# A change to a kernel

A Trainium2 kernel in raw Bass for eight cores. Each change is traced through the code before it is run; then its result is given, and at the end why.

## The inputs

From the reference program:

~~~python
D_MODEL = 1024
BATCH = 1
SEQ = 1024
DEPTH = 1
CHUNK = 64
NORM_EPS = 1e-6
NEG_INF = -1e30
SWA_HEADS = 8
SWA_KV_HEADS = 2
SWA_HEAD_DIM = 64
SWA_WINDOW = 128
SWA_WINDOW_CHUNKS = SWA_WINDOW // CHUNK
DIFF_HEADS = 4
DIFF_HEAD_DIM = 64
DIFF_Q_BLOCK = 128
A_Q = SWA_HEADS * SWA_HEAD_DIM
A_KV = SWA_KV_HEADS * SWA_HEAD_DIM
B_QK = DIFF_HEADS * 2 * DIFF_HEAD_DIM
B_V = DIFF_HEADS * 2 * DIFF_HEAD_DIM
N_BRANCHES = 2
GATE_W = N_BRANCHES * D_MODEL
SPLIT_WIDTHS = (A_Q, A_KV, A_KV, B_QK, B_QK, B_V, GATE_W)
IN_WIDTH = sum(SPLIT_WIDTHS)
PEER_HEADS = 8
PEER_N_KEYS = 128
PEER_EXPERTS = PEER_N_KEYS * PEER_N_KEYS
PEER_QUERY_DIM = 256
PEER_HALF = PEER_QUERY_DIM // 2
PEER_TOPK = 16
PEER_TOKEN_BLOCK = 128
kernel_name = "hybrid_swa_sink_diffattn_peer_block"
_drawn_inputs = setup_inputs
def setup_inputs(seed: int = 0) -> dict:
    key = jax.random.key(seed)
    ks = jax.random.split(key, 18)
    D = D_MODEL
    nrm = lambda k, shape, s: jax.random.normal(k, shape, jnp.float32) * s
    return {
        "x": nrm(ks[0], (BATCH, SEQ, D), 1.0),
        "norm_mix_g": 1.0 + nrm(ks[1], (DEPTH, D), 0.02),
        "w_in": nrm(ks[2], (DEPTH, D, IN_WIDTH), D ** -0.5),
        "gate_bias": nrm(ks[3], (DEPTH, GATE_W), 0.1),
        "sinks": nrm(ks[4], (DEPTH, SWA_HEADS), 0.5),
        "diff_lambda": nrm(ks[5], (DEPTH, 4, DIFF_HEAD_DIM), 0.1),
        "diff_subln_g": 1.0 + nrm(ks[6], (DEPTH, 2 * DIFF_HEAD_DIM), 0.02),
        "w_up_a": nrm(ks[7], (DEPTH, A_Q, D), A_Q ** -0.5),
        "w_up_b": nrm(ks[8], (DEPTH, B_V, D), B_V ** -0.5),
        "w_out": nrm(ks[9], (DEPTH, D, D), D ** -0.5),
        "norm_ffn_g": 1.0 + nrm(ks[10], (DEPTH, D), 0.02),
        "peer_wq": nrm(ks[11], (DEPTH, D, PEER_HEADS * PEER_QUERY_DIM), D ** -0.5),
        "peer_subkeys": nrm(ks[12], (DEPTH, PEER_HEADS, 2, PEER_N_KEYS, PEER_HALF), PEER_HALF ** -0.5),
        "peer_u": nrm(ks[13], (DEPTH, PEER_EXPERTS, D), D ** -0.5),
        "peer_v": nrm(ks[14], (DEPTH, PEER_EXPERTS, D), PEER_HEADS ** -0.5),
        "norm_final_g": 1.0 + nrm(ks[15], (D,), 0.02),
    }
def setup_inputs(seed=0):
    import zlib
    import numpy as np
    out = dict(_drawn_inputs(seed))
    spreads = {}
    factors = {'sinks': 6.239, 'diff_subln_g': 3.192, 'norm_final_g': 8.196, 'norm_ffn_g': 3.649}
    for name, (base, spread) in spreads.items():
        noise = np.random.default_rng([zlib.crc32(name.encode()), seed]).standard_normal(out[name].shape)
        drawn = base * np.exp(spread * noise) if base else spread * noise
        out[name] = __import__('jax').numpy.asarray(drawn.astype(out[name].dtype))
    for name, factor in factors.items():
        out[name] = (out[name] * factor).astype(out[name].dtype)
    return out
~~~

## The kernel

This version passes the check below. Parts that the changes do not touch are left out, as marked.

~~~python
import numpy as np
import concourse.bass as bass
from concourse import mybir
from concourse.alu_op_type import AluOpType as ALU
F32 = mybir.dt.float32
F32R = mybir.dt.float32r
U32 = mybir.dt.uint32
ACT = mybir.ActivationFunctionType
AX = mybir.AxisListType
CORES = 8
P = 128
D = 1024
T = 1024
KT = D // P
SLOTS = T // P
WC = 256
CHUNK, HD = 64, 64
EPS = 1e-6
LAMBDA_INIT = 0.2
SWA_HEADS, DIFF_HEADS = 8, 4
QA, KA, VA, QB, KB, VB, GL = 0, 512, 640, 768, 1280, 1792, 2304
PH, NK, TOPK = 8, 128, 16
EXPERTS = NK * NK
PICKS = PH * TOPK
SHORT = TOPK // 2
CANDS = TOPK + (TOPK - 1) * SHORT
LOWEST = -3.0e38
CHUNKS = ([("K", 0), ("K", 1), ("Q", 0), ("Q", 1), ("Q", 2), ("Q", 3), ("SW", 0), ("V", 0), ("V", 1)]
          + [("G", c) for c in range(8)] + [("U", c) for c in range(4)] + [("O", c) for c in range(4)]
          + [("W", h) for h in range(PH)])
NUMBER = {c: n for n, c in enumerate(CHUNKS)}
SPLIT = [n for n, (kind, _) in enumerate(CHUNKS) if kind != "W"]
HIGH_KB = [64, 72, 80, 88, 96, 104]
RAW_KB = [144, 168, 180, 152, 160, 40, 32, 24, 16, 8, 48, 56, 136]
RAW = [0, 1, 2, 3, 0, 4, 1, 2, 0, 1, 5, 6, 7, 8, 9, 2, 0, 3, 1, 4, 10, 11, 5, 6, 7, 12, 8, 9, 2, 0, 10, 11, 5]
KEY_ORDER = [2, 0, 1, 3, 6, 7, 4, 5]
V_ORDER = list(range(SLOTS))[::-1]
def column_and_half(n):
    kind, c = CHUNKS[n]
    return (c % 2, c // 2) if kind == "O" else (c // 2, c % 2)
def high_slot(n):
    return n % len(HIGH_KB)
def before_high(n):
    before = [m for m in SPLIT if m < n and high_slot(m) == high_slot(n)]
    return before[-1] if before else None
def raw_slot(n):
    return RAW[n]
def raw_loads(n):
    return 16 * sum(raw_slot(m) == raw_slot(n) for m in range(n + 1))
HALF = KT // 2
WIDE = 2 * WC
NEAR = SLOTS // 2
X_PIECES = ([(0, 0, NEAR), (0, NEAR, SLOTS), (1, 0, NEAR), (1, NEAR, SLOTS)]
            + [(k, 0, SLOTS) for k in range(2, KT)])
FIRST_PIECES = [(0, 1), (1, 2), (2, 4)]
def x_piece(k, s):
    return max(i for i, (at_k, s0, _) in enumerate(X_PIECES) if at_k == k and s0 <= s)
FOURS = PICKS // 4 - 3
_sizes = [4] * FOURS + [2, 2] + [1] * (PICKS - 4 * FOURS - 4)
GROUPS = [(sum(_sizes[:i]), sum(_sizes[:i + 1])) for i in range(len(_sizes))]
GROUP_OF = [i for i, (a, b) in enumerate(GROUPS) for _ in range(a, b)]
ROW_KB = [64, 72, 80, 88, 96, 104, 152, 160, 168, 128, 136, 24, 16, 8]
ROWS, NEW_ROWS = len(ROW_KB), 13
DIAGS = 4
FRONT = [
    ("slab", 0), ("first_high", 0), ("first_low", 0), ("slab", 1), ("first_high", 1), ("first_low", 1), ("slab", 2), ("slab", 3),
    ("first_high", 2), ("first_low", 2), ("slab", 4), ("slab", 5), ("split", 1)]
FRONT += [("slab", _p) for _p in range(6, len(X_PIECES))]
FRONT += [("first_keys",)] + [("key_slice", _k) for _k in range(1, KT)]
FRONT += [("square", _s) for _s in range(SLOTS)]
FRONT += [
    ("rstd",), ("split", 2), ("key_keep", 0), ("key_keep", 1), ("split", 3), ("query", 0), ("split", 4), ("query", 1), ("split", 5),
    ("query", 2), ("key_out", 2), ("key_out", 0), ("key_out", 1), ("query_out", 0), ("split", 6), ("query", 3), ("key_high", 2),
    ("key_high", 0), ("key_high", 1), ("key_out", 3), ("key_out", 6), ("key_out", 7), ("key_out", 4), ("key_out", 5), ("split", 7),
    ("query_out", 1), ("swa_kv", 0), ("key_high", 3), ("swa_kv", 1), ("split", 8), ("lambda", 0), ("lambda", 1), ("turn_q", 0), ("turn_q", 1),
    ("swa_kv_out",), ("query_split",), ("key_high", 6), ("key_high", 7), ("key_high", 4), ("key_high", 5), ("key_low", 0), ("key_low", 1),
    ("value", 7, 0), ("turn_k",), ("value", 7, 1), ("swa_scores",), ("value_out", 7), ("swa_softmax",), ("key_low", 2), ("key_low", 3),
    ("value", 6, 0), ("value", 6, 1), ("scores", 0), ("value_out", 6), ("value", 5, 0), ("swa_turn", 0), ("swa_turn", 1), ("swa_turn", 2), ("swa_turn", 3),
    ("value", 5, 1), ("swa_recip",), ("swa_values",), ("softmax", 0), ("value_out", 5), ("key_low", 4), ("key_low", 5), ("value", 4, 0), ("scores", 1),
    ("split", 9), ("value", 4, 1), ("value_out", 4), ("turn_w", 0, 0), ("turn_w", 0, 1), ("softmax", 1), ("key_low", 6), ("key_low", 7),
    ("value", 3, 0), ("scores", 2), ("split", 10), ("value", 3, 1), ("value_out", 3), ("turn_w", 1, 0), ("turn_w", 1, 1), ("softmax", 2),
    ("value", 2, 0), ("scores", 3), ("value", 2, 1), ("value_out", 2), ("split", 11), ("turn_w", 2, 0), ("turn_w", 2, 1), ("softmax", 3),
    ("value", 1, 0), ("value", 1, 1), ("value_out", 1), ("split", 12), ("value", 0, 0), ("turn_w", 3, 0), ("turn_w", 3, 1), ("value", 0, 1),
    ("split", 13), ("value_out", 0), ("gate", 0), ("attend", 0), ("attend", 1), ("split", 14), ("gate", 1), ("attend", 2), ("attend", 3),
    ("split", 15), ("gate_out", 0), ("turn_o", 0), ("gate", 2), ("split", 16), ("low_o", 0), ("gate", 3), ("head_norm",), ("gate_out", 1),
    ("split", 17), ("gate", 4), ("turn_o", 1), ("low_o", 1), ("split", 18), ("gate", 5), ("gate_out", 2), ("split", 19), ("gate", 6),
    ("split", 20), ("sigmoid", 0), ("sigmoid", 1), ("gate", 7), ("gate_out", 3), ("split", 21), ("up", 0), ("sigmoid", 2), ("sigmoid", 3), ("up", 1),
    ("merge", 0), ("merge", 1), ("split", 22), ("up", 2), ("turn_m", 0), ("turn_m", 1), ("low_m", 0), ("low_m", 1), ("up", 3),
    ("merge", 2), ("merge", 3), ("out", 0, None, 0, 4), ("split", 23), ("turn_m", 2), ("turn_m", 3), ("low_m", 2),
    ("low_m", 3), ("out", 1, 0, 0, 4), ("out", 1, 1, 0, 4), ("split", 24), ("out", 2, None, 0, 4), ("residual", 0), ("residual", 1),
    ("out", 3, 0, 0, 4), ("turn_x2", 0), ("residual", 2), ("turn_x2", 1), ("out", 3, 1, 0, 4), ("turn_x2", 2), ("residual", 3), ("query2_first", 0, 4),
    ("turn_x2", 3), ("query2_first", 4, 6),
    ("query2_first", 6, KT), ("query2", 0), ("key_scores", 0), ("norm2", 0), ("query2", 1), ("dots_x",), ("keys", 0),
    ("sums", 0), ("picks", 0), ("norm2", 1)]
# ... lines 95 to 98 left out
BACK = []
# ... lines 100 to 114 left out
def used_wait(eng, sems, n):
    kind, c = CHUNKS[n]
    sem, value = {"V": (("v_near", 1), ("v_sum", SLOTS))[c if kind == "V" else 0], "Q": ("q_sum", c + 1), "SW": ("swa_kv_sum", 1), "K": (("k_near", 1), ("k_sum", SLOTS))[c if kind == "K" else 0],
                  "G": ("gate_sum", c + 1), "U": ("up_sum", c + 1), "O": ("out_sum", (1, 2, 3, 5)[c % 4]),
                  "W": ("q2_sum", c + 1)}[kind]
    eng.wait_ge(sems[sem], value)
def f32(ap):
    return ap.bitcast(F32)
def rep(ap, axis, n):
    ap = ap.unsqueeze(axis)
    return ap.broadcast_to([n if a == axis else c for a, c in enumerate(ap.shape)])
def wide(t, k, cols=slice(None)):
    return t[:, 2 * k:2 * k + 2, :].rearrange("p i c -> p (i c)")[:, cols]
def three_pass(nc, out, ah, al, bh, bl, first, last):
    nc.tensor.matmul(out, ah, bh, start=first, stop=False)
    nc.tensor.matmul(out, ah, bl, start=False, stop=False)
    return nc.tensor.matmul(out, al, bh, start=False, stop=last)
def build_program(nc):
    def dram(name, shape, kind="ExternalInput"):
        return nc.dram_tensor(name, shape, F32, kind=kind).ap()
# ... lines 135 to 151 left out
    def at(name, kb, shape, dtype=F32):
        return nc.alloc_sbuf_tensor_at(name, shape, dtype, offset=16512 + int(kb * 1024))
    bank = nc.alloc_psum_tensor("banks", [P, 8, 512], F32)
# ... lines 155 to 197 left out
    q2T = [at(f"q2T{u}", 192 + u, [P, 2, P]) for u in range(2)]
# ... lines 199 to 204 left out
    expert, gate_w, hidden, act, act_w = (
        at(n, kb, [P, PICKS], U32 if n == "expert" else F32)
        for n, kb in (("expert", 199), ("gate_w", 199.5), ("hidden", 200), ("act", 200.5), ("act_w", 201)))
    top = at("top", 201.5, [P, 2, TOPK])
    top_i = at("top_index", 201.625, [P, 2, TOPK], U32)
    top_f = at("top_index_f", 201.75, [P, 2, TOPK])
# ... lines 211 to 219 left out
    expert_f = at("expert_f", 202.5625, [P, TOPK])
# ... lines 221 to 237 left out
    rs_turned = at("rstd_turned", 197.625, [P, 32])
    g_mix = at("mix_gain", 207.71875, [P, KT])
    S = {}
    def sem(*names):
        for n in names:
            S[n] = nc.alloc_semaphore(n)
    x_in = [nc.alloc_semaphore(f"x_in{s}") for s in range(SLOTS)]
    w_in = [nc.alloc_semaphore(f"w_in{s}") for s in range(len(RAW_KB))]
    xT_in = [nc.alloc_semaphore(f"x_turned_in{p}") for p in range(len(X_PIECES))]
    row_in = [nc.alloc_semaphore(f"row_in{s}") for s in range(ROWS)]
    sem("ident_in", "gain_in", "first_in", "second_in", "small_in", "swa_tab_in", "gate_bias_in", "subkeys_in", "x_own_in", "gain_ffn_in", "diff_tab_in",
        "gain_final_in", "rstd_kept", "rstd_k_in", "last_v_in", "stored", "eps_set",
        "sumsq", "std", "x_hi", "k_kept", "first_hi", "w_hi", "v_out", "q_out", "qT_out", "swa_kv_out", "kT_swa_out", "lam_exp", "swa_exped",
        "swa_t_out",
        "k_hi", "q_hi", "exped", "t_out", "head_std", "sig_done", "oT_out", "mT_hi", "x1_squared", "std2", "x_ps", "x2T_out",
        "q2T_out", "keys_out",
        "best_exped", "gelued", "diag_made", "std3",
        "dve", "slopes_set", "rstd", "rstd_turned", "k_scaled", "k_out", "q_lo", "x_lo", "first_lo", "w_lo", "lam_sum", "swa_masked", "o_swa", "masked", "weighed", "o_out",
        "head_squared", "o_ready", "oT_lo", "gate_added", "merged", "mT_lo", "x1_added", "x1_summed", "x1_gained", "rstd2", "best_in", "picked",
        "dotted", "act_weighed", "acc_summed", "normed",
        "k_near", "v_near", "v_sum", "q_sum", "q_turned", "swa_kv_sum", "k_turned", "swa_scored", "swa_turned", "swa_valued", "k_sum", "scored",
        "turned", "valued", "gate_sum", "o_turned", "up_sum", "m_turned", "out_sum", "x2_turned", "q2_sum",
        "key_scored", "half_added", "added")
    x_ps = bank[:, 0:2, :].rearrange("p b c -> p (b c)")
    with nc.Block() as block:
        @block.sync
        def _(eng):
            def load(n):
                before = [m for m in range(n) if raw_slot(m) == raw_slot(n)]
                if before:
                    used_wait(eng, S, before[-1])
                eng.dma_start(raw[raw_slot(n)][:, :, :], weights[n]).then_inc(w_in[raw_slot(n)], 16)
            def load_x(s):
                eng.dma_start(x_raw[s][:, :], x_rows[s]).then_inc(x_in[s], 16)
            def load_xT(p):
                k, s0, s1 = X_PIECES[p]
                eng.dma_start(xk[k][:, s0:s1, :], x_turned[k][:, s0:s1, :]).then_inc(xT_in[p], 16)
            load_xT(0)
            eng.dma_start(g_mix[:, :], mix_gain).then_inc(S["gain_in"], 16)
            for (k0, k1), came, pieces in zip(FIRST_PIECES, (S["first_in"], S["second_in"], w_in[0]), ((1,), (2, 3), (4, 5))):
                eng.dma_start(raw[0][:, 2 * k0:2 * k1, :], weights[0][:, 2 * k0:2 * k1, :]).then_inc(came, 16)
                for p in pieces:
                    load_xT(p)
            load(1)
            for p in range(6, len(X_PIECES)):
                load_xT(p)
            for s in range(6):
                load_x(s)
            eng.dma_start(ident, ident_d).then_inc(S["ident_in"], 16)
            for s in range(6, SLOTS):
                eng.wait_ge(S["x_lo"], x_piece(s - 6, SLOTS - 1) + 1)
                load_x(s)
            for n in range(2, 5):
                load(n)
            eng.wait_ge(S["sumsq"], 2)
            load(5)
            eng.dma_start(iota[:, :], iota_d).then_inc(S["small_in"], 16)
            eng.dma_start(sink[:, :], sinks.partition_broadcast(P)).then_inc(S["small_in"], 16)
            eng.dma_start(lam_in[:, :, :], diff_lambda.partition_broadcast(P)).then_inc(S["small_in"], 16)
            eng.dma_start(g_sub[:, :], subln_g.partition_broadcast(P)).then_inc(S["small_in"], 16)
            for n in range(NUMBER["SW", 0], NUMBER["G", 0]):
                load(n)
            eng.wait_ge(S["sumsq"], SLOTS)
            eng.dma_start(swa_tab[:, :], swa_bias).then_inc(S["swa_tab_in"], 16)
            eng.dma_start(diff_tab[:, :], diff_bias).then_inc(S["diff_tab_in"], 16)
            load(NUMBER["G", 0])
            eng.wait_ge(S["k_scaled"], 2 * DIFF_HEADS)
            eng.dma_start(x_own[:, :], x_rows[0]).then_inc(S["x_own_in"], 16)
            for n in range(NUMBER["G", 1], NUMBER["G", 3]):
                eng.wait_ge(S["v_sum"], n - NUMBER["G", 1] + 3)
                load(n)
            eng.wait_ge(S["scored"], 2)
            for b in range(2):
                eng.dma_start(bias[b][:, :], gate_bias[b * D:(b + 1) * D].partition_broadcast(P)).then_inc(S["gate_bias_in"], 16)
            eng.wait_ge(S["v_sum"], 5)
            load(NUMBER["G", 3])
            eng.wait_ge(S["masked"], DIFF_HEADS)
            eng.dma_start(gain_ffn[:, :], gains["norm_ffn_g"].partition_broadcast(P)).then_inc(S["gain_ffn_in"], 16)
            eng.dma_start(gain_final[:, :], gains["norm_final_g"].partition_broadcast(P)).then_inc(S["gain_final_in"], 16)
            eng.wait_ge(S["v_sum"], 6)
            load(NUMBER["G", 4])
            eng.wait_ge(S["turned"], 6)
            load(NUMBER["U", 0])
            eng.wait_ge(S["v_sum"], 7)
            for n in range(NUMBER["G", 5], NUMBER["U", 0]):
                load(n)
            eng.wait_ge(S["turned"], 8)
            load(NUMBER["U", 2])
            load(NUMBER["U", 1])
# ... lines 327 to 341 left out
        def _(eng):
# ... lines 343 to 347 left out
            for j in range(PICKS):
                if j < 2:
                    eng.wait_ge(S["picked"], j + 1)
                elif j == SHORT or j % TOPK == 0:
                    eng.wait_ge(S["picked"], j // TOPK + 3)
                if ROW_KB[j % ROWS] == RAW_KB[raw_slot(NUMBER["W", 1])] and j < ROWS:
                    used_wait(eng, S, NUMBER["W", 1])
                if j == NEW_ROWS:
                    used_wait(eng, S, len(CHUNKS) - 1)
                if j >= ROWS:
                    eng.wait_ge(S["added"], j - ROWS + 1)
                if j == PICKS - 1:
                    eng.wait_ge(S["picked"], PH + 3)
                if j < PICKS - 1:
                    eng.indirect_dma_start(rows[j % ROWS][:, :], None, experts,
                                           bass.IndirectOffsetOnAxis(expert[:, j:j + 1], 0)).then_inc(row_in[j % ROWS], 16)
                else:
                    for i, came in enumerate((row_in[j % ROWS], S["last_v_in"])):
# ... lines 366 to 369 left out
        def _(eng):
            def two(t, s, k):
                return t[:, s, 0, k, :], t[:, s, 1, k, :]
            def turn(pairs):
                for dst, src in pairs:
                    last = nc.tensor.transpose(dst, src, ident)
                return last
            def half_product(to, left, n, start, stop, cols=slice(None), k0=0, k1=HALF):
                u, r, first = high_slot(n), raw_slot(n), HALF * column_and_half(n)[1]
                for k in range(k0, k1):
                    last = three_pass(nc, to, left[0](first + k), left[1](first + k), wide(wh[u], k, cols),
                                      wide(wl[r], k, cols), start and k == k0, stop and k == k1 - 1)
                return last
            def x_tile(s):
                return [lambda k, i=i: xT[:, s, i, k, :] for i in range(2)]
            def key_bank(h, half):
                return bank[:, 2 * h + half, :].rearrange("p (s t) -> p s t", s=NEAR)
            def query2(h, i, to, k0, k1):
                n = NUMBER["W", h]
                eng.wait_ge(w_in[raw_slot(n)], raw_loads(n))
                for k in range(k0, k1):
                    last = nc.tensor.matmul(to, raw[raw_slot(n)][:, k, i * P:(i + 1) * P], x2T[:, k, :], start=k == 0,
                                            stop=k == KT - 1)
                return last
            for step, *a in FRONT + BACK:
# ... lines 395 to 408 left out
                elif step == "key_slice":
# ... lines 410 to 417 left out
                    for i, (h, half) in enumerate(order if k < KT - 1 else sorted(order)):
                        t, w = slice(NEAR * half, NEAR * half + NEAR), slice(h * P, (h + 1) * P)
                        if i == 0 or k < KT - 1:
                            eng.wait_ge(S["x_lo"], x_piece(k, NEAR * half if k < KT - 1 else SLOTS - 1) + 1)
                        last = three_pass(nc, key_bank(h, half), high[:, w], low[:, w], xT[:, t, 0, k, :], xT[:, t, 1, k, :], False,
                                          k == KT - 1)
# ... lines 424 to 441 left out
                elif step == "query":
# ... lines 443 to 445 left out
                    if c % 2 == 0:
                        eng.wait_ge(S["k_kept"], c // 2 + 1)
                    half_product(bank[:, c // 2, :], x_tile(0), n, c % 2 == 0, c % 2 == 1).then_inc(S["q_sum"], 1)
                elif step == "turn_q":
                    c = a[0]
# ... lines 451 to 509 left out
                elif step == "turn_w":
# ... lines 511 to 516 left out
                    turn([(bank[:, 6 + r, i * P:(i + 1) * P], s_diff[h % 2][:, 0, (4 * r + i) * P:(4 * r + i + 1) * P])
                          for i in range(4)]).then_inc(S["turned"], 1)
                elif step == "attend":
                    h = a[0]
# ... lines 521 to 568 left out
                elif step == "out":
# ... lines 570 to 573 left out
                    eng.wait_ge(S["w_lo"], SPLIT.index(n) + 1)
                    eng.wait_ge(S["mT_lo"], 2 * late + k1 // 2)
                    if column == 0:
                        half_product(bank[:, 0, :], merged_t, n, late == 0, late == 1).then_inc(S["out_sum"], 1)
# ... lines 578 to 582 left out
                        if part or late:
                            last.then_inc(S["out_sum"], 1)
                elif step == "turn_x2":
                    c = a[0]
                    eng.wait_ge(S["x1_gained"], c + 1)
                    if c >= 2:
                        eng.wait_ge(S["x2T_out"], c - 1)
                    else:
                        eng.wait_ge(S["mT_lo"], 4)
                    turn([(bank[:, 6 + c % 2, i * P:(i + 1) * P], x1g[:, (2 * c + i) * P:(2 * c + i + 1) * P])
                          for i in range(2)]).then_inc(S["x2_turned"], 1)
                elif step == "query2_first":
                    k0, k1 = a
                    eng.wait_ge(S["x2T_out"], k1 // 2)
                    eng.wait_ge(S["gate_added"], 4)
                    last = [query2(0, i, bank[:, 4 + i, 0:P], k0, k1) for i in range(2)][-1]
                    if k1 == KT:
                        last.then_inc(S["q2_sum"], 1)
                elif step == "query2":
                    h = a[0]
                    if h:
                        if h == 1:
                            eng.wait_ge(S["x2T_out"], 4)
                        else:
                            eng.wait_ge(S["q2T_out"], h - 1)
                        for i in range(2):
                            last = query2(h, i, bank[:, 4 + 2 * (h % 2), i * P:(i + 1) * P], 0, KT)
                        last.then_inc(S["q2_sum"], 1)
                elif step == "key_scores":
                    h = a[0]
                    eng.wait_ge(S["q2T_out"], h + 1)
                    if h:
                        eng.wait_ge(S["keys_out"], h)
                    else:
                        eng.wait_ge(S["subkeys_in"], 16)
                    for i in range(2):
                        last = nc.tensor.matmul(bank[:, 7, i * P:(i + 1) * P], q2T[h % 2][:, i, :],
                                                skT[:, 2 * h + i, :], start=True, stop=True)
                    last.then_inc(S["key_scored"], 1)
                elif step == "dots_x":
                    for b in range(2):
                        nc.tensor.matmul(bank[:, 2 + b, :], ident, x1[:, b * 512:(b + 1) * 512], start=True, stop=False)
                elif step == "add":
                    j = a[0]
                    eng.wait_ge(S["diag_made"], j + 1)
                    if j == PICKS - 1:
                        eng.wait_ge(S["last_v_in"], 16)
                    for b in range(2):
                        last = nc.tensor.matmul(bank[:, 2 + b, :], diag[j % DIAGS][:, :],
                                                rows[j % ROWS][:, D + b * 512:D + (b + 1) * 512],
                                                start=False, stop=j == PICKS - 1)
                        if j == PICKS - 1 and b == 0:
                            last.then_inc(S["half_added"], 1)
                    last.then_inc(S["added"], 1)
        @block.scalar
        def _(eng):
            def copy(dst, src, name, scale=1.0):
                nc.scalar.activation(dst, src, ACT.Copy, scale=scale).then_inc(S[name], 1)
            eng.wait_ge(S["eps_set"], 1)
            nc.scalar.activation(sd[:, 15:16], eps[:, :], ACT.Sqrt)
            for step, *a in FRONT + BACK:
# ... lines 644 to 653 left out
                elif step == "square":
                    s = a[0]
                    eng.wait_ge(x_in[s], 16)
                    if s:
                        eng.wait_ge(S["sumsq"], s)
                    nc.scalar.activation(squares[:, :], x_raw[s][:, :], ACT.Square,
                                         accum_out=ss[:, s:s + 1]).then_inc(S["sumsq"], 1)
                elif step == "rstd":
                    eng.wait_ge(S["sumsq"], SLOTS)
                    nc.scalar.activation(sd[:, 0:SLOTS], ss[:, 0:SLOTS], ACT.Sqrt, bias=eps[:, :],
                                         scale=1.0 / D).then_inc(S["std"], 1)
# ... lines 665 to 674 left out
                elif step == "query_out":
                    c = a[0]
                    eng.wait_ge(S["q_sum"], 2 * c + 2)
                    copy(q_rows[:, c * WIDE:(c + 1) * WIDE], bank[:, c, :], "q_out", rs[:, 0:1])
                elif step == "turn_q":
# ... lines 680 to 728 left out
                elif step == "turn_w":
                    h, r = a
                    eng.wait_ge(S["turned"], 2 * h + r + 1)
                    copy(wT_diff[h][:, 4 * r:4 * r + 4, :].rearrange("p i t -> p (i t)"), bank[:, 6 + r, :], "t_out")
                elif step == "head_norm":
# ... lines 734 to 752 left out
                    eng.wait_ge(S["x1_added"], c + 1)
                    nc.scalar.activation(squares2[:, w], x1[:, w], ACT.Square,
                                         accum_out=ss[:, 12 + c:13 + c]).then_inc(S["x1_squared"], 1)
                elif step == "norm2" and a[0] == 0:
                    eng.wait_ge(S["x1_summed"], 1)
                    nc.scalar.activation(sd[:, 12:13], ss[:, 8:9], ACT.Sqrt, bias=eps[:, :],
                                         scale=1.0 / D).then_inc(S["std2"], 1)
                elif step == "turn_x2":
                    c = a[0]
                    eng.wait_ge(S["x2_turned"], c + 1)
                    copy(x2T[:, 2 * c:2 * c + 2, :].rearrange("p k t -> p (k t)"), bank[:, 6 + c % 2, 0:WC], "x2T_out")
                elif step == "dots_x":
                    copy(x_ps, x1g[:, :], "x_ps")
                elif step == "query2":
                    h = a[0]
                    eng.wait_ge(S["q2_sum"], h + 1)
                    if h >= 2:
                        eng.wait_ge(S["key_scored"], h - 1)
                    turned = bank[:, 4 + 2 * (h % 2), 0:WC].rearrange("p (i t) -> p i t", i=2) if h else bank[:, 4:6, 0:P]
                    copy(q2T[h % 2][:, :, :], turned, "q2T_out")
                elif step == "key_scores":
                    h = a[0]
                    eng.wait_ge(S["key_scored"], h + 1)
                    copy(key_s[:, h, :], bank[:, 7, 0:WC], "keys_out")
                elif step == "shares":
                    h = a[0]
                    eng.wait_ge(S["best_in"], h + 1)
                    eng.wait_ge(S["rstd2"], 1)
                    nc.scalar.activation(best_e[:, :], best_e[:, :], ACT.Exp, scale=rs[:, 12:13],
                                         accum_out=best_n[:, 0:1]).then_inc(S["best_exped"], 1)
                elif step == "gelu":
                    g = slice(*GROUPS[a[0]])
                    eng.wait_ge(S["dotted"], GROUPS[a[0]][1])
                    nc.scalar.activation(act[:, g], hidden[:, g], ACT.Gelu, scale=rs[:, 12:13]).then_inc(S["gelued"], 1)
                elif step == "add":
                    j = a[0]
                    eng.wait_ge(S["act_weighed"], GROUP_OF[j] + 1)
                    if j >= DIAGS:
                        eng.wait_ge(S["added"], j - DIAGS + 1)
                    nc.scalar.activation(diag[j % DIAGS][:, :], ident, ACT.Copy,
                                         scale=act_w[:, j:j + 1]).then_inc(S["diag_made"], 1)
            nc.scalar.activation(sd[:, 14:15], eps[:, :], ACT.Sqrt)
            for b in range(2):
                if b:
                    eng.wait_ge(S["added"], PICKS)
                else:
                    eng.wait_ge(S["half_added"], 1)
                nc.scalar.activation(squares2[:, b * 512:(b + 1) * 512], bank[:, 2 + b, :], ACT.Square,
                                     accum_out=ss[:, 9 + b:10 + b]).then_inc(S["sumsq"], 1)
            eng.wait_ge(S["acc_summed"], 1)
            nc.scalar.activation(sd[:, 13:14], ss[:, 11:12], ACT.Sqrt, bias=eps[:, :], scale=1.0 / D).then_inc(S["std3"], 1)
        @block.vector
        def _(eng):
            links = [0]
            def link(ins):
                links[0] += 1
                ins.then_inc(S["dve"], 1)
                eng.wait_ge(S["dve"], links[0])
            def minus(dst, src, hi, name):
                nc.vector.tensor_tensor(dst, src, f32(hi), ALU.subtract).then_inc(S[name], 1)
            def first_picks():
                link(nc.vector.tensor_copy(top_f[:, :, 0:SHORT], top_i[:, :, 0:SHORT]))
                link(nc.vector.scalar_tensor_tensor(out=expert_f[:, 0:1], in0=top_f[:, 0, 0:1], scalar=float(NK),
                                                    in1=top_f[:, 1, 0:1], op0=ALU.mult, op1=ALU.add))
                nc.vector.tensor_copy(expert[:, 0:1], expert_f[:, 0:1]).then_inc(S["picked"], 1)
                sums = cand[:, 0:SHORT * SHORT]
                link(nc.vector.tensor_tensor(sums.rearrange("p (a b) -> p a b", b=SHORT), rep(top[:, 0, 0:SHORT], 2, SHORT),
                                             rep(top[:, 1, 0:SHORT], 1, SHORT), ALU.add))
                link(nc.vector.max(best[:, 0:SHORT], sums))
                link(nc.vector.max_index(best_i[:, 0:SHORT], best[:, 0:SHORT], sums))
                nc.vector.tensor_single_scalar(rank_i[:, 0:SHORT], best_i[:, 0:SHORT], 3, ALU.logical_shift_right)
                link(nc.vector.tensor_single_scalar(rank_i[:, SHORT:TOPK], best_i[:, 0:SHORT], SHORT - 1,
                                                    ALU.bitwise_and))
                ranks = rank[:, 0, :]
                link(nc.vector.tensor_copy(ranks, rank_i[:, :]))
                pairs = hot[:, 0, :, 0:SHORT].rearrange("p (q k) r -> p q k r", q=2)
                link(nc.vector.tensor_tensor(hot[:, 0, :, 0:SHORT], rep(ranks, 2, SHORT), rep(iota[:, 0:SHORT], 1, TOPK),
                                             ALU.is_equal))
                link(nc.vector.tensor_tensor(pairs, pairs, rep(top_f[:, :, 0:SHORT], 2, SHORT), ALU.mult))
                link(nc.vector.tensor_reduce(found[:, 0, :], hot[:, 0, :, 0:SHORT], axis=AX.X, op=ALU.add))
                link(nc.vector.scalar_tensor_tensor(out=expert_f[:, 0:SHORT], in0=found[:, 0, 0:SHORT], scalar=float(NK),
                                                    in1=found[:, 0, SHORT:TOPK], op0=ALU.mult, op1=ALU.add))
                nc.vector.tensor_copy(expert[:, 1:SHORT], expert_f[:, 1:SHORT]).then_inc(S["picked"], 1)
            def top16(n, values, left_of, out, out_i, midway=None):
                for r in range(n):
# ... lines 838 to 858 left out
            for step, *a in FRONT + BACK:
# ... lines 860 to 873 left out
                elif step == "rstd":
                    eng.wait_ge(S["std"], 1)
                    nc.vector.reciprocal(rs[:, 0:SLOTS], sd[:, 0:SLOTS]).then_inc(S["rstd"], 1)
                    eng.wait_ge(S["rstd"], 1)
                    link(nc.vector.tensor_copy(rs_wide[:, 0:SLOTS], rs[:, 0:SLOTS]))
                    nc.vector.transpose(rs_turned[:, :], rs_wide[:, :]).then_inc(S["rstd_turned"], 1)
# ... lines 880 to 883 left out
                elif step == "key_out":
# ... lines 885 to 889 left out
                    else:
                        eng.wait_ge(S["k_sum"], a[0] + 1)
                    nc.vector.tensor_tensor(ks[h][:, t], ks[h][:, t] if a[0] < 2 else bank[:, a[0], :], rstd_k[:, t], ALU.mult).then_inc(S["k_scaled"], 1)
                elif step == "key_low":
                    h, half = divmod(a[0], 2)
# ... lines 895 to 900 left out
                elif step == "lambda" and a[0] == 0:
                    eng.wait_ge(S["small_in"], 64)
                    for m in range(2):
                        nc.vector.tensor_tensor_reduce(
                            out=lam_prod[:, m, :], in0=lam_in[:, 2 * m, :], in1=lam_in[:, 2 * m + 1, :], scale=1.0,
                            scalar=0.0, op0=ALU.mult, op1=ALU.add, accum_out=lam[:, m:m + 1]).then_inc(S["lam_sum"], 1)
                    link(nc.vector.tensor_scalar(g_sub[:, :], g_sub[:, :], 1.0 - LAMBDA_INIT, None, ALU.mult))
                elif step == "lambda":
# ... lines 909 to 911 left out
                elif step == "swa_scores":
# ... lines 913 to 921 left out
                    nc.vector.tensor_tensor(es[:, :], sink[:, :], mx[:, :], ALU.subtract)
                    nc.vector.tensor_scalar(ng[:, :], mx[:, :], -1.0, None, ALU.mult).then_inc(S["swa_masked"], 1)
                elif step == "swa_recip":
                    eng.wait_ge(S["swa_exped"], SWA_HEADS // 2)
                    link(nc.vector.tensor_tensor(sm[:, :], sm[:, :], es[:, :], ALU.add))
                    link(nc.vector.reciprocal(rc[:, :], sm[:, :]))
                elif step == "swa_values":
                    eng.wait_ge(S["swa_valued"], 1)
                    nc.vector.tensor_tensor(o[:, 0:512].rearrange("p (h e) -> p h e", e=HD),
                                            bank[:, 7, :].rearrange("p (h e) -> p h e", e=HD),
                                            rep(rc[:, :], 2, HD), ALU.mult).then_inc(S["o_swa"], 1)
                elif step == "scores":
                    h = a[0]
                    eng.wait_ge(S["scored"], h + 1)
                    eng.wait_ge(S["diff_tab_in"], 16)
                    if h >= 2:
                        eng.wait_ge(S["turned"], 2 * h - 2)
                    elif h:
                        eng.wait_ge(S["swa_valued"], 1)
# ... lines 941 to 947 left out
                    link(last)
                    nc.vector.tensor_scalar(ng_d[:, h, :], mx_d[:, h, :], -4.0 ** -h, None, ALU.mult).then_inc(S["masked"], 1)
                elif step == "softmax":
                    h = a[0]
# ... lines 952 to 957 left out
                    nc.vector.scalar_tensor_tensor(out=s2[:, 0, :], in0=s2[:, 1, :], scalar=ratio[:, h:h + 1],
                                                   in1=s2[:, 0, :], op0=ALU.mult, op1=ALU.add).then_inc(S["weighed"], 1)
                elif step == "attend":
                    h = a[0]
                    oh = o[:, (4 + h) * P:(5 + h) * P]
                    eng.wait_ge(S["valued"], h + 1)
                    nc.vector.tensor_scalar(oh, bank[:, 6 + h % 2, h * P:(h + 1) * P], rc_d[:, h, 0:1], None,
                                            ALU.mult).then_inc(S["o_out"], 1)
                    eng.wait_ge(S["o_out"], h + 1)
                    nc.vector.tensor_tensor_reduce(out=bank[:, 6 + h % 2, h * P:(h + 1) * P], in0=oh, in1=oh, scale=1.0, scalar=0.0,
                                                   op0=ALU.mult, op1=ALU.add,
                                                   accum_out=ss[:, 8 + h:9 + h]).then_inc(S["head_squared"], 1)
                elif step == "gate_out":
# ... lines 971 to 975 left out
                    nc.vector.scalar_tensor_tensor(
                        out=sig[:, c // 2, (c % 2) * WIDE:(c % 2 + 1) * WIDE], in0=bank[:, 4 + c % 2, :],
                        scalar=rs[:, 0:1], in1=bias[c // 2][:, c % 2 * WIDE:(c % 2 + 1) * WIDE], op0=ALU.mult,
                        op1=ALU.add).then_inc(S["gate_added"], 1)
                elif step == "head_norm":
                    eng.wait_ge(S["head_std"], 1)
# ... lines 982 to 992 left out
                elif step == "merge":
# ... lines 994 to 998 left out
                    link(nc.vector.tensor_tensor(sig[:, :, w], sig[:, :, w],
                                                 bank[:, 2 + first:4 + first, c % 2 * WC:(c % 2 + 1) * WC], ALU.mult))
                    nc.vector.tensor_tensor(merged[:, w], sig[:, 0, w], sig[:, 1, w], ALU.add).then_inc(S["merged"], 1)
                elif step == "low_m":
                    c = a[0]
# ... lines 1004 to 1007 left out
                elif step == "residual":
# ... lines 1009 to 1011 left out
                    if c == 0:
                        eng.wait_ge(S["x_own_in"], 16)
                        eng.wait_ge(S["gain_ffn_in"], 16)
                    nc.vector.tensor_tensor(x1[:, w], bank[:, (0, 0, 1, 2)[c], (c == 1) * WC:(c == 1) * WC + WC], x_own[:, w], ALU.add).then_inc(S["x1_added"], 1)
                    eng.wait_ge(S["x1_added"], c + 1)
                    nc.vector.tensor_tensor(x1g[:, w], x1[:, w], gain_ffn[:, w], ALU.mult).then_inc(S["x1_gained"], 1)
                elif step == "norm2" and a[0] == 0:
                    eng.wait_ge(S["x1_squared"], 4)
# ... lines 1020 to 1063 left out
                        nc.vector.tensor_copy(last_uv[:, :], last_f[:, :]).then_inc(S["picked"], 1)
# ... lines 1065 to 1091 left out
def bias_tables(core):
    q = np.arange(P)[:, None]
    k = np.concatenate([np.arange(P), np.arange(P) - P])[None, :]
    behind = q // CHUNK - k // CHUNK
    seen = ((behind == 0) | (behind == 1)) & (k + core * P >= 0)
    swa = np.where(seen, -4.0 * np.abs(q - k), -8e30)
    k = (np.arange(P)[None, :] - P * np.arange(SLOTS)[:, None]).reshape(1, T)
    seen = (k // CHUNK <= q // CHUNK) & (k + core * P >= 0)
    diff = np.where(seen, -2.0 * np.abs(q - k), -8e30)
    return swa.astype(np.float32), diff.astype(np.float32)
# ... lines 1102 to 1142 left out
    for core in range(CORES):
# ... lines 1144 to 1152 left out
~~~

## The check

Each version is built for the chip and then run in the instruction-level simulator with its race detector on. The run must end, and the outputs must be finite and agree with the reference within bounds. A version can fail by a data race, a semaphore race, a deadlock, NaN or inf, wrong values, a read of memory that it has not written, or a refusal by the build. The simulator fills memory that was never written with NaN and refuses most reads of bytes that still belong to an earlier tile.

## Change 1, to the kernel above

~~~diff
--- before.py
+++ after.py
@@ -32,7 +32,7 @@
 SPLIT = [n for n, (kind, _) in enumerate(CHUNKS) if kind != "W"]
 HIGH_KB = [64, 72, 80, 88, 96, 104]
 RAW_KB = [144, 168, 180, 152, 160, 40, 32, 24, 16, 8, 48, 56, 136]
-RAW = [0, 1, 2, 3, 0, 4, 1, 2, 0, 1, 5, 6, 7, 8, 9, 2, 0, 3, 1, 4, 10, 11, 5, 6, 7, 12, 8, 9, 2, 0, 10, 11, 5]
+RAW = [0, 1, 2, 3, 0, 4, 10, 1, 2, 0, 5, 6, 7, 8, 9, 1, 2, 3, 0, 4, 10, 11, 5, 6, 7, 12, 8, 9, 2, 0, 10, 11, 5]
 KEY_ORDER = [2, 0, 1, 3, 6, 7, 4, 5]
 V_ORDER = list(range(SLOTS))[::-1]
 def column_and_half(n):
@@ -69,14 +69,14 @@
 FRONT += [("first_keys",)] + [("key_slice", _k) for _k in range(1, KT)]
 FRONT += [("square", _s) for _s in range(SLOTS)]
 FRONT += [
-    ("rstd",), ("split", 2), ("key_keep", 0), ("key_keep", 1), ("split", 3), ("query", 0), ("split", 4), ("query", 1), ("split", 5),
-    ("query", 2), ("key_out", 2), ("key_out", 0), ("key_out", 1), ("query_out", 0), ("split", 6), ("query", 3), ("key_high", 2),
+    ("rstd",), ("split", 2), ("key_keep", 0), ("key_keep", 1), ("split", 3), ("query", 0), ("lambda", 0), ("split", 4), ("query", 1), ("split", 5),
+    ("lambda", 1), ("query", 2), ("key_out", 2), ("key_out", 0), ("key_out", 1), ("query_out", 0), ("split", 6), ("query", 3), ("key_high", 2),
     ("key_high", 0), ("key_high", 1), ("key_out", 3), ("key_out", 6), ("key_out", 7), ("key_out", 4), ("key_out", 5), ("split", 7),
-    ("query_out", 1), ("swa_kv", 0), ("key_high", 3), ("swa_kv", 1), ("split", 8), ("lambda", 0), ("lambda", 1), ("turn_q", 0), ("turn_q", 1),
+    ("query_out", 1), ("swa_kv", 0), ("key_high", 3), ("swa_kv", 1), ("split", 8), ("turn_q", 0), ("turn_q", 1),
     ("swa_kv_out",), ("query_split",), ("key_high", 6), ("key_high", 7), ("key_high", 4), ("key_high", 5), ("key_low", 0), ("key_low", 1),
     ("value", 7, 0), ("turn_k",), ("value", 7, 1), ("swa_scores",), ("value_out", 7), ("swa_softmax",), ("key_low", 2), ("key_low", 3),
-    ("value", 6, 0), ("value", 6, 1), ("scores", 0), ("value_out", 6), ("value", 5, 0), ("swa_turn", 0), ("swa_turn", 1), ("swa_turn", 2), ("swa_turn", 3),
-    ("value", 5, 1), ("swa_recip",), ("swa_values",), ("softmax", 0), ("value_out", 5), ("key_low", 4), ("key_low", 5), ("value", 4, 0), ("scores", 1),
+    ("value", 6, 0), ("value", 6, 1), ("scores", 0), ("value_out", 6), ("value", 5, 0), ("swa_turn", 0), ("swa_turn", 1), ("value", 5, 1),
+    ("swa_turn", 2), ("swa_turn", 3), ("swa_recip",), ("value", 4, 0), ("swa_values",), ("softmax", 0), ("value_out", 5), ("key_low", 4), ("key_low", 5), ("scores", 1),
     ("split", 9), ("value", 4, 1), ("value_out", 4), ("turn_w", 0, 0), ("turn_w", 0, 1), ("softmax", 1), ("key_low", 6), ("key_low", 7),
     ("value", 3, 0), ("scores", 2), ("split", 10), ("value", 3, 1), ("value_out", 3), ("turn_w", 1, 0), ("turn_w", 1, 1), ("softmax", 2),
     ("value", 2, 0), ("scores", 3), ("value", 2, 1), ("value_out", 2), ("split", 11), ("turn_w", 2, 0), ("turn_w", 2, 1), ("softmax", 3),
@@ -250,14 +250,14 @@
         "sumsq", "std", "x_hi", "k_kept", "first_hi", "w_hi", "v_out", "q_out", "qT_out", "swa_kv_out", "kT_swa_out", "lam_exp", "swa_exped",
         "swa_t_out",
         "k_hi", "q_hi", "exped", "t_out", "head_std", "sig_done", "oT_out", "mT_hi", "x1_squared", "std2", "x_ps", "x2T_out",
-        "q2T_out", "keys_out",
+        "q2T_half", "q2T_out", "keys_out",
         "best_exped", "gelued", "diag_made", "std3",
         "dve", "slopes_set", "rstd", "rstd_turned", "k_scaled", "k_out", "q_lo", "x_lo", "first_lo", "w_lo", "lam_sum", "swa_masked", "o_swa", "masked", "weighed", "o_out",
         "head_squared", "o_ready", "oT_lo", "gate_added", "merged", "mT_lo", "x1_added", "x1_summed", "x1_gained", "rstd2", "best_in", "picked",
         "dotted", "act_weighed", "acc_summed", "normed",
         "k_near", "v_near", "v_sum", "q_sum", "q_turned", "swa_kv_sum", "k_turned", "swa_scored", "swa_turned", "swa_valued", "k_sum", "scored",
         "turned", "valued", "gate_sum", "o_turned", "up_sum", "m_turned", "out_sum", "x2_turned", "q2_sum",
-        "key_scored", "half_added", "added")
+        "key_scored", "half_added", "added", "q2_half", "most_added")
     x_ps = bank[:, 0:2, :].rearrange("p b c -> p (b c)")
     with nc.Block() as block:
         @block.sync
@@ -289,13 +289,14 @@
                 load_x(s)
             for n in range(2, 5):
                 load(n)
+            load(NUMBER["SW", 0])
             eng.wait_ge(S["sumsq"], 2)
             load(5)
             eng.dma_start(iota[:, :], iota_d).then_inc(S["small_in"], 16)
             eng.dma_start(sink[:, :], sinks.partition_broadcast(P)).then_inc(S["small_in"], 16)
             eng.dma_start(lam_in[:, :, :], diff_lambda.partition_broadcast(P)).then_inc(S["small_in"], 16)
             eng.dma_start(g_sub[:, :], subln_g.partition_broadcast(P)).then_inc(S["small_in"], 16)
-            for n in range(NUMBER["SW", 0], NUMBER["G", 0]):
+            for n in range(NUMBER["V", 0], NUMBER["G", 0]):
                 load(n)
             eng.wait_ge(S["sumsq"], SLOTS)
             eng.dma_start(swa_tab[:, :], swa_bias).then_inc(S["swa_tab_in"], 16)
@@ -595,7 +596,10 @@
                     k0, k1 = a
                     eng.wait_ge(S["x2T_out"], k1 // 2)
                     eng.wait_ge(S["gate_added"], 4)
-                    last = [query2(0, i, bank[:, 4 + i, 0:P], k0, k1) for i in range(2)][-1]
+                    for i in range(2):
+                        last = query2(0, i, bank[:, 4 + i, 0:P], k0, k1)
+                        if k1 == KT and i == 0:
+                            last.then_inc(S["q2_half"], 1)
                     if k1 == KT:
                         last.then_inc(S["q2_sum"], 1)
                 elif step == "query2":
@@ -610,12 +614,17 @@
                         last.then_inc(S["q2_sum"], 1)
                 elif step == "key_scores":
                     h = a[0]
-                    eng.wait_ge(S["q2T_out"], h + 1)
+                    if h == 0:
+                        eng.wait_ge(S["q2T_half"], 1)
+                    else:
+                        eng.wait_ge(S["q2T_out"], h + 1)
                     if h:
                         eng.wait_ge(S["keys_out"], h)
                     else:
                         eng.wait_ge(S["subkeys_in"], 16)
                     for i in range(2):
+                        if h == 0 and i:
+                            eng.wait_ge(S["q2T_out"], 1)
                         last = nc.tensor.matmul(bank[:, 7, i * P:(i + 1) * P], q2T[h % 2][:, i, :],
                                                 skT[:, 2 * h + i, :], start=True, stop=True)
                     last.then_inc(S["key_scored"], 1)
@@ -765,10 +774,16 @@
                     copy(x_ps, x1g[:, :], "x_ps")
                 elif step == "query2":
                     h = a[0]
+                    if h == 0:
+                        eng.wait_ge(S["q2_half"], 1)
+                        copy(q2T[0][:, 0, :], bank[:, 4, 0:P], "q2T_half")
+                        eng.wait_ge(S["q2_sum"], 1)
+                        copy(q2T[0][:, 1, :], bank[:, 5, 0:P], "q2T_out")
+                        continue
                     eng.wait_ge(S["q2_sum"], h + 1)
                     if h >= 2:
                         eng.wait_ge(S["key_scored"], h - 1)
-                    turned = bank[:, 4 + 2 * (h % 2), 0:WC].rearrange("p (i t) -> p i t", i=2) if h else bank[:, 4:6, 0:P]
+                    turned = bank[:, 4 + 2 * (h % 2), 0:WC].rearrange("p (i t) -> p i t", i=2)
                     copy(q2T[h % 2][:, :, :], turned, "q2T_out")
                 elif step == "key_scores":
                     h = a[0]
@@ -811,10 +826,9 @@
             def minus(dst, src, hi, name):
                 nc.vector.tensor_tensor(dst, src, f32(hi), ALU.subtract).then_inc(S[name], 1)
             def first_picks():
+                nc.vector.scalar_tensor_tensor(out=expert[:, 0:1], in0=top_i[:, 0, 0:1], scalar=float(NK),
+                                               in1=top_i[:, 1, 0:1], op0=ALU.mult, op1=ALU.add).then_inc(S["picked"], 1)
                 link(nc.vector.tensor_copy(top_f[:, :, 0:SHORT], top_i[:, :, 0:SHORT]))
-                link(nc.vector.scalar_tensor_tensor(out=expert_f[:, 0:1], in0=top_f[:, 0, 0:1], scalar=float(NK),
-                                                    in1=top_f[:, 1, 0:1], op0=ALU.mult, op1=ALU.add))
-                nc.vector.tensor_copy(expert[:, 0:1], expert_f[:, 0:1]).then_inc(S["picked"], 1)
                 sums = cand[:, 0:SHORT * SHORT]
                 link(nc.vector.tensor_tensor(sums.rearrange("p (a b) -> p a b", b=SHORT), rep(top[:, 0, 0:SHORT], 2, SHORT),
                                              rep(top[:, 1, 0:SHORT], 1, SHORT), ALU.add))
~~~

### Trace

1. The hunks, in order.
- `RAW` changes: n=6 (SW) slot 1→10, n=7 (V0) 2→1, n=8 (V1) 0→2, n=9 (G0) 1→0, n=15 (G6) 2→1, n=16 (G7) 0→2, n=18 (U1) 1→0. The rest is unchanged.
- `FRONT`: both `lambda` steps move up, between the query steps. `("value", 5, 1)` now sits between the `swa_turn` steps, and `("value", 4, 0)` before `swa_values`.
- Semaphores: `q2T_half`, `q2_half`, `most_added`.
- Sync queue: `load(NUMBER["SW", 0])` moves to just after `load(4)`. The later loop starts at V0.
- Tensor: `query2_first` increments `q2_half` after its bank 4 group. `key_scores` 0 waits for the two halves separately.
- Scalar: `query2` 0 becomes two copies, from bank 4 and bank 5.
- Vector: `first_picks` makes `expert[:, 0:1]` from `top_i` in one instruction.

2. Slot addresses. `RAW_KB[10]` is 48. A raw chunk takes KT × WC × 4 = 8 × 256 × 4 = 8192 bytes (indexing `raw[..][:, k, i * P:(i + 1) * P]` over eight k and 256 columns). SW therefore fills KB 48 to 56. In the old table the first user of slot 10 was n=20 (U3), long after the values. In the new one it is n=6, near the start. Question: what lives in KB 48 to 56 then?

3. The allocation of `xT` is in left-out lines, but printed lines constrain it. The access `xT[:, s, i, k, :]`, with 8 slots, 2 parts, 8 k and 128 columns, gives each tile 2 × 8 × 128 × 4 = 8192 bytes. The slices `xT[:, t, 0, k, :]` with `t` spanning four slots make it one tensor of 64 KB. Values run 7, 6, 5, 4, 3, 2, 1, 0. The passing sync code waits for `v_sum` thus:
- G1 (slot 5, KB 40): `v_sum` ≥ 3, so tiles 7, 6, 5 are finished.
- G2 (slot 6, KB 32): ≥ 4, tile 4 finished.
- G3 (slot 7, KB 24): ≥ 5, tile 3.
- G4 (slot 8, KB 16): ≥ 6, tile 2.
- G5 (slot 9, KB 8): ≥ 7, tile 1.
Each wait matches tile s at KB 8·s, so `xT` starts at KB 0 and ends at 64, exactly where `HIGH_KB` starts. Tile 6 is then KB 48 to 56, which is slot 10. The base is inferred, but a base that leaves 48 free would have to lie 16 KB or more below zero.

4. What holds the SW load back? In `load(6)`, `before = [m for m in range(n) if raw_slot(m) == raw_slot(n)]` looks at slots 0, 1, 2, 3, 0, 4. None is 10, so no `used_wait` is issued. No explicit wait stands in front of `load(NUMBER["SW", 0])`. On the same queue the preceding `load(4)` has slot 0, last used by n=0, K half 0: `k_near` ≥ 1. That is the only progress beyond the x loads (`x_lo` ≥ x_piece(1, 7)+1 = 4) known when the DMA starts.

5. Who reads tile 6 afterwards? `("value", 6, 0)` and `("value", 6, 1)` multiply `x_tile(6)` by V0 and V1. V0 (n=7) is loaded only after SW, on the same queue, and into slot 1, whose previous user K1 requires `k_sum` ≥ 8. So value 6 always reads after the SW DMA was issued. Nothing rewrites `xT` in between; the x pieces are split once in the front. `key_slice` far halves also read `xT[:, 4:8, ...]`; `k_near`, by its name and use, concerns only K's first chunk, and those reads for later k may still be running. On a chip an ordered read would anyway return weight bytes in place of x.

6. Is there an ordering between the SW DMA and those value 6 reads? `swa_kv` waits for `w_in[10]` through the split of n=6, so a chain may reach value 6 via `w_hi` and `w_lo`. That would turn those accesses into an ordered overwrite and, on a chip, finite wrong values. The other pairs remain: the DMA write against the key slices on tile 6 for k = 4 to 7 (K1, `split` 1, finishes with `k_sum`), and against the scalar and vector writers of `xT` for late pieces. K0 and K1 are column_and_half (0,0) and (0,1), so `k_near` is the end of k = 0 to 3. After it, `key_slice` 4 to 7 read `xT[:, 4:8, 0, k, :]` and `xT[:, 4:8, 1, k, :]`, both inside each tile. The DMA has no wait on `k_sum`. This is an unordered write against reads in KB 48 to 56. The Trainium skill's DMA page says semaphore waits are what order an issuing queue; none is here.

7. Remaining `RAW` slots. V0 in slot 1 waits `k_sum` 8. V1 in slot 2 waits Q0, `q_sum` 1. G0 in slot 0 waits Q2, `q_sum` 3. G6 in slot 1 waits `v_near` 1. G7 in slot 2 waits `v_sum` 8. U1 in slot 0 waits `gate_sum` 1. Per-slot load order still follows n, slot 0 being 0, 4, 9, 18, 29, so the counts of `raw_loads` hold. Closed by `used_wait`.

8. Could the earlier lambda deadlock? Vector waits `small_in` ≥ 64 before split 4. Sync issues those four loads after `k_near`, `sumsq` 2 and load 5 (slot 4, first use). None needs split 4; all squares precede. No cycle. `lam_in`'s place is in left-out lines, so its overlap is not judged. The banks of the moved `swa_turn` steps are left out too.

9. Query halves. Tensor finishes bank 4 (k 6, 7), increments `q2_half`, then runs bank 5. Scalar reads bank 4 meanwhile: different banks, so no collision under the PSUM rule of the Trainium skill. `copy(q2T[0][:, 0, :]...)` then increments `q2T_half`; `key_scores` 0 reads half 0 after it and half 1 after `q2T_out` 1. The count of `q2T_out` stays one per h. `continue` skips nothing else for h=0. This closes.

10. `first_picks`: uint32 inputs are converted to fp32 internally, and 127·128+127 = 16383 is below 2^24, hence exact. The output in `expert` is uint32 in SBUF, as the old copy wrote. `picked` still gets one increment there. The write of `top_i` was read first by the copy before, so the link in front serves the new reader; those lines are partly left out. `most_added` has no printed user and does no harm.

11. Weighing. The query halves, lambda and picks close on printed lines. The SW load into slot 10 lands on x tile 6 with no wait covering the tile's readers. Key slices 4 to 7 overlap it unordered, so the race detector should meet that before any output comparison; on a chip wrong values would follow from value 6. The doubt is the inferred base of `xT`. The forecast is a data race.

Verdict before the run: it fails with a data race (chance of passing: 10 in 100).

### Result

The version failed with a data race.

~~~text
RaceCondition: Single-core race (core 0)
WRITE(w_raw10_92) without proper synchronization with prior op READ(xT_49) which is DVE instruction #29, but this WRITE is only synchronized with DVE instructions through #27. The current op is SDMA packets on HWDGE queue of SP (qSPDynamicHW) engines 0,1,2,3,4,5,6,7,8,9,10,11,12,13,14,15 (#27 on engine 0).
Prior Instruction I-3376 : DVE TensorScalarPtr wait:S[x_hi]>=7 out=[dt.float32r@xT_49_set+1536:[[16384, 128], [2048, 8], [1, 128]]] in=[dt.float32@x_slab4_107_set:[[1024, 128], [1, 1024]], dt.float32@mix_gain_217_set+4:[[8, 128], [1, 1]], dt.float32@xT_49_set+512:[[16384, 128], [2048, 8], [1, 128]]] op0=AluOpType.mult reverse0=False op1=AluOpType.subtract reverse1=False apply_transpose=False is_tensor_scalar_addr=False is_scalar_tensor_tensor=True is_tensor_tensor_scan=False negate_second_output=False  update:S[x_lo]++1
Current Instruction I-251 :  SP DMACopy out=[dt.float32@w_raw10_92_set:[[2048, 128], [1, 2048]]] in=[dt.float32@weights_set+1572864:[[2048, 128], [1, 2048]]] queue=qSPDynamicHW mode=Copy oob_is_err=True cce_op=AluOpType.bypass single_packet=False ant_dge_precooked=True  update:S[w_in10]+=16
~~~

## Trying a fix

Step 6 found it: offset 1572864 is chunk 6 (SW), written by `w_raw10_92`; the reader, DVE #29, splits `x_slab4` after `x_hi` 7, beyond the write's DVE #27. SW needs a slot outside `xT`; restoring `RAW` supplies slot 1 with `k_sum` 8, keeping its early load.

~~~diff
--- before.py
+++ after.py
@@ -33,5 +33,5 @@
 HIGH_KB = [64, 72, 80, 88, 96, 104]
 RAW_KB = [144, 168, 180, 152, 160, 40, 32, 24, 16, 8, 48, 56, 136]
-RAW = [0, 1, 2, 3, 0, 4, 10, 1, 2, 0, 5, 6, 7, 8, 9, 1, 2, 3, 0, 4, 10, 11, 5, 6, 7, 12, 8, 9, 2, 0, 10, 11, 5]
+RAW = [0, 1, 2, 3, 0, 4, 1, 2, 0, 1, 5, 6, 7, 8, 9, 2, 0, 3, 1, 4, 10, 11, 5, 6, 7, 12, 8, 9, 2, 0, 10, 11, 5]
 KEY_ORDER = [2, 0, 1, 3, 6, 7, 4, 5]
 V_ORDER = list(range(SLOTS))[::-1]
~~~

Slot 1 lies at KB 168, outside `xT`, and its K1 readers are covered by `k_sum` 8. That count needs only loads already queued, so no cycle arises, and per-slot order and `raw_loads` stay consistent. The remaining risk is a hidden fault in the moved `lambda` or `swa_turn` steps, whose buffers and banks stand in left-out lines. A pass is more likely than not. Chance of passing: 80 in 100.

The patched version passed the check.

The run confirms that SW in slot 1, behind `k_sum` ≥ 8, is free of the reported overlay, and that the rest of the change passes with it; it was not run on a chip. The patch cures the fault. It gives up the SW load without a K1 wait and the change's whole new slot order. "Keeping its early load" holds only for its place in the queue: `load(5)` and the small loads now also stand behind `k_sum` ≥ 8.

## Why change 1 failed

The rule that decides the case comes from the code and the message: a slot's first load must be ordered after the last use of whatever else holds those bytes. Before the change SW shared slot 1 with K1, so `used_wait` supplied the wait that slot 1 needs, and slot 10 was first used by U3, n = 20.

A chip would be harmed: the DMA overwrites the split, gain-scaled x that key slices and value 6 still need, and the DMA page of the Trainium skill leaves ordering to semaphore waits.

The trace in hindsight. Steps 3, 4 and 6 decided it: slot 10 lies on tile 6, and `load(6)` has no predecessor to wait for. Step 11 put the key slices' reads first, whereas the message names the vector split of piece 6, which step 6 had listed only in passing.

Step 5 is false in "Nothing rewrites `xT` in between": the reported instruction, k = 4, writes `xT` at element 1536 and is not ordered before the DMA.

The base of `xT` in step 3 was inferred from the `v_sum` waits 3 to 7. The message confirms 16384 elements per partition, 64 KB, and that slot 10 overlaps `xT`; the exact base, and with it the tile, stays unprinted. The wrong values of value 6 were not seen in a run. Step 8 left the place of `lam_in` open and step 10 rested partly on unseen links; the patched version passed with those parts in it, though none was tested alone.

To carry over. When a slot table moves a chunk to an earlier load, look up what else occupies that slot's bytes at that time. A wait built from earlier users of the same slot gives nothing at the first use.
